# A change to a kernel

A Trainium2 kernel in Tile. Each change is traced through the code before it is run; then its result is given, and at the end why.

## The inputs

From the reference program:

~~~python
D_MODEL = 1024
BATCH = 1
SEQ = 512
DEPTH = 2
DEC_BATCH = 1
DEC_SEQ = 32
PAST_LEN = 128
CHUNK = 64
N_MEM = 256
BRANCH = 2 * D_MODEL
MIX_W = 3 * D_MODEL // 2
MEM_W = D_MODEL // 2
MEM_HEADS = 4
MEM_HD = MEM_W // MEM_HEADS
RW_HD = 64
RW_HEADS = MIX_W // RW_HD
LORA = 64
RW_PROJ = 3 * MIX_W + 2 * LORA
RW_IN = RW_PROJ + MEM_W + BRANCH
DF_HD = 64
DF_HEADS = MIX_W // (2 * DF_HD)
DF_VD = 2 * DF_HD
DF_IN = 3 * MIX_W + MEM_W + BRANCH
Q_BLOCK = 128
N_RWKV = (DEPTH + 1) // 2
N_DIFF = DEPTH // 2
EPS = 1e-6
GN_EPS = 64e-5
NEG_INF = -1e30
kernel_name = 'hybrid_rwkv7_diffattn_stream_step'
~~~

The reference program's inputs, by name, type and shape:

~~~text
x_prompt: float32 [1, 512, 1024]
mem_prompt: float32 [1, 256, 1024]
x_sample: float32 [1, 32, 1024]
state_rwkv: float32 [1, 1, 24, 64, 64]
state_shift: float32 [1, 1, 4736]
cache_k: float32 [1, 1, 128, 12, 128]
cache_v: float32 [1, 1, 128, 12, 128]
cache_mem_k: float32 [2, 1, 256, 4, 128]
cache_mem_v: float32 [2, 1, 256, 4, 128]
norm_w: float32 [2, 1024]
mem_norm_w: float32 [2, 1024]
w_mem_k: float32 [2, 1024, 512]
w_mem_v: float32 [2, 1024, 512]
w_out: float32 [2, 2048, 1024]
final_norm_w: float32 [1024]
rw_in: float32 [1, 1024, 7296]
rw_mu: float32 [1, 4736]
rw_w0: float32 [1, 1536]
rw_w_up: float32 [1, 64, 1536]
rw_a0: float32 [1, 1536]
rw_a_up: float32 [1, 64, 1536]
rw_k_k: float32 [1, 1536]
rw_k_a: float32 [1, 1536]
rw_r_k: float32 [1, 24, 64]
rw_ln_w: float32 [1, 1536]
rw_ln_b: float32 [1, 1536]
df_in: float32 [1, 1024, 7168]
df_lq1: float32 [1, 64]
df_lk1: float32 [1, 64]
df_lq2: float32 [1, 64]
df_lk2: float32 [1, 64]
df_subln: float32 [1, 128]
~~~

## The kernel

This version passes the check below. Parts that the changes do not touch are left out, as marked.

~~~python
import math
from contextlib import ExitStack
from itertools import chain, islice
import concourse.bass as bass
import concourse.tile as tile
from concourse import mybir
from concourse.masks import make_identity
F32 = mybir.dt.float32
F32R = mybir.dt.float32r
BF16 = mybir.dt.bfloat16
I32 = mybir.dt.int32
AF = mybir.ActivationFunctionType
ALU = mybir.AluOpType
AX = mybir.AxisListType
P = 128
D = 1024
KT = D // P
TP = 512
TS = 32
T = TP + TS
TH = T // 2
NS = 16
MIXW = 1536
NPAIR = MIXW // P
NMEM = 256
MH = 4
# ... lines 27 to 31 left out
QB, KB = 2, 1
# ... lines 33 to 35 left out
SGB = 2
HNB = 3
NGATED = 4
MADE = 6
# ... lines 40 to 80 left out
OUT_ORDER = [0, 1, 2, 3, 4, 5, 6, 7, 8, 9, 10, 12, 13, 14, 15, 11]
# ... lines 82 to 87 left out
ZW = 9 * P
# ... lines 89 to 94 left out
class Trunk:
    def __init__(self, ctx, tc, a, outs):
        self.ctx, self.tc, self.nc, self.a, self.o = ctx, tc, tc.nc, a, outs
    def pool(self, name, bufs, space=None, ctx=None, side=None):
        kw = {"reuse_waits": "tile", "side": side} if space is None else {"space": space}
        return (ctx or self.ctx).enter_context(self.tc.tile_pool(name=name, bufs=bufs, **kw))
    def order(self, later, first):
# ... lines 102 to 124 left out
        for src, n in rows:
# ... lines 126 to 128 left out
    def columns(self, par, name, pool=None, tag="m"):
        src, n = par
        out = self.c.tile([P, n], F32, name=name)
        ps = (pool or self.psm).tile([P, 512], F32, tag=tag, name="ps_par")
# ... lines 133 to 159 left out
    def consts_rwkv(self, c):
# ... lines 161 to 182 left out
        for c0, n, base in ((0, 4, 0), (4, 1, -2)):
            nc.gpsimd.iota(t4[:, c0 : c0 + n], pattern=[[-4, n], [-1, 2], [0, 64]], base=base, channel_multiplier=1,
# ... lines 185 to 199 left out
        for at, w in ((64, 1.0), (96, -2.0), (98, 1.0), (100, 1.0)):
            cl2 = c.tile([NCL * NBLK, 1], F32, name=f"cl{at}")
            self.ve.tensor_scalar(cl2[:], cl[:], float(at), None, ALU.is_ge)
# ... lines 203 to 212 left out
        self.nlam = self.c.tile([P, 1], F32, name="nlam")
# ... lines 214 to 218 left out
        nc.gpsimd.memset(self.q20[:], 1.0)
        nc.gpsimd.memset(self.uz[:].bitcast(F32), 0.0)
        nc.gpsimd.memset(self.rr[:].bitcast(F32), 0.0)
    def pads(self, t):
        for c0 in (1024 + 32, 1024 + 96):
            self.nc.gpsimd.memset(t[:, c0 : c0 + 32], 0.0)
    def load(self, src, c0):
        h = KT // 2
# ... lines 227 to 233 stand in the diff
        if self.made:
            return self.made.pop(0)
        w, todo = self.split(self.early.pop(0) if self.early else self.load(src, c0))
        for fn, _ in todo:
            fn()
# ... lines 239 to 247 stand in the diff
    def split(self, raw):
        hi = self.wp.tile([P, KT, P], F32R, tag="whi", name="whi", bufs=2)
        lo = self.wp.tile([P, KT, P], F32R, tag="wlo", name="wlo", bufs=2)
        todo = []
        for q in range(2):
            k = slice(q * KT // 2, (q + 1) * KT // 2)
            todo.append((lambda k=k, q=q: self.ae.copy(hi[:, k], raw[q][:]), 0.0))
            todo.append((lambda k=k, q=q: self.ve.tensor_tensor(lo[:, k], raw[q][:], hi[:, k].bitcast(F32), ALU.subtract),
                         LATER))
        return (hi, lo), todo
    def put_off(self, fn, us=0.0):
        self.later.append((fn, us))
        return fn
    def until(self, fn):
        while any(f is fn for f, _ in self.later):
            self.later.pop(0)[0]()
    def some(self, room):
# ... lines 265 to 267 left out
        if self.later and 0 < self.later[0][1] <= room and self.place_no > self.acted + 1:
            fn, us = self.later.pop(0)
            fn()
        if self.later and self.later[0][1] == 0:
            self.later.pop(0)[0]()
            self.acted = self.place_no
        return us
    def gemm(self, blocks, xs, evac, cols=T, parts=2):
        nc = self.nc
        h = cols // parts
        n = len(blocks)
        for s in range(parts):
            ps = self.psg.tile([P, 512], F32, tag="g", name="ps_g")
            out = ps[:, :h]
            v = slice(s * h, s * h + h)
            for b, ((hi, lo), (xh, xl)) in enumerate(zip(blocks, xs)):
                for k in range(KT):
                    self.te.matmul(out, hi[:, k, :], xh[:, k, v], start=(b == 0 and k == 0), stop=False)
                    self.te.matmul(out, hi[:, k, :], xl[:, k, v], start=False, stop=False)
                    self.te.matmul(out, lo[:, k, :], xh[:, k, v], start=False, stop=(b == n - 1 and k == KT - 1))
            evac(out, v)
    def proj(self, src, c0, evac):
        self.gemm([self.weights(src, c0)], [(self.hh, self.hl)], evac)
        self.used()
    def steps(self, w, evac):
        for v in (slice(0, TH), slice(TH, T)):
            if len(self.open) > 1:
                self.until(self.open.pop(0))
            ps = self.psg.tile([P, 512], F32, tag="g", name="ps_g")
            for k in range(KT):
                for t, x in ((0, self.hh), (0, self.hl), (1, self.hh)):
                    self.te.matmul(ps[:, :TH], w[t][:, k, :], x[:, k, v], start=k == 0 and x is self.hh and t == 0,
                                             stop=k == KT - 1 and t == 1)
                    if k == KT - 1 and t == 1:
                        self.open.append(evac(ps[:, :TH], v))
# ... lines 303 to 306 left out
    def inputs(self):
        a, w36, w12 = self.a, NPROJ - 1, 12
        w = a["rw_in"][0]
        self.ordered = True
        with ExitStack() as ctx:
# ... lines 312 to 322 left out
            def keys(*ks):
# ... lines 324 to 347 left out
            self.ident = self.c.tile([P, P], F32, name="ident")
# ... lines 349 to 360 left out
            rb, hs = two[:, :NMEM], two[:, NMEM : 2 * NMEM].rearrange("p (k t) -> p k t", k=KT)
            pk = [self.psg.tile([P, 512], F32, tag="g", name="ps_g") for _ in range(3)]
            pk.append(self.psx.tile([P, 512], F32, tag="x", name="ps_x"))
# ... lines 364 to 366 left out
            src, out = self.mem_source(0, 0)
# ... lines 368 to 378 left out
            def key(k):
# ... lines 380 to 400 left out
            def turned(k):
                ps = ps_t[k] = self.psc.tile([P, 512], F32, tag="c", name="ps_t")
                for i in range(4):
                    self.te.transpose(ps[:, i * P : i * P + P], xp[i][:, k * P : k * P + P], self.ident[:])
# ... lines 405 to 495 left out
    def shifted(self, j, tag, bufs, w=None):
        p = self.rp
        raw = self.raw0[0]
        self.raw0.reverse()
        made = {}
        def evac(ps, v):
# ... lines 502 to 505 left out
        def tail():
            self.ae.copy(self.shc[:, :, j : j + 1], raw[:, TP : T + 1 : TS].unsqueeze(2))
            made["out"] = p.tile([P, T], F32, tag=tag, name=tag, bufs=bufs)
# ... lines 509 to 548 left out
    def rw_prep(self, st, rkv):
# ... lines 550 to 577 left out
        def turned(q, s, dst, bias):
            h = slice(s * TH, s * TH + TH)
            ps = self.psm.tile([P, 512], F32, tag="m", name="ps_wa")
            self.te.matmul(ps[:, :TH], uh[:, q, :], self.lora[q][:, h], start=True, stop=False)
            self.te.matmul(ps[:, :TH], uz[:, q, :], self.lora[q][:, h], start=False, stop=True)
            self.ae.activation(dst[:, h], ps[:, :TH], AF.Tanh, bias=col(bias), scale=0.5)
# ... lines 584 to 635 left out
        for q, c0, n in ((0, 0, TP), (1, TP, TS)):
# ... lines 637 to 683 left out
        ps = [self.psm.tile([P, 512], F32, tag="m", name="ps_ats") for _ in range(2)]
# ... lines 685 to 709 left out
        ps = self.psm.tile([P, 512], F32, tag="m", name="ps_bts")
# ... lines 711 to 765 left out
    def rw_at(self, st):
        at, ats, sc2 = st["at"], st["ats"], st["sc2"]
# ... lines 768 to 775 left out
    def rw_merge(self, st):
        at, p = st["at"], self.rb2
# ... lines 778 to 785 left out
        ps = self.psx.tile([P, 512], F32, tag="x", name="ps_w1")
# ... lines 787 to 793 left out
        ps = self.psx.tile([P, 512], F32, tag="x", name="ps_w2")
# ... lines 795 to 800 left out
    def place(self, st, c):
        at, ats, sv, bt = (st[n] for n in ("at", "ats", "sv", "bt"))
        e = c % 2
        zs, ro = (self.H[1], self.H[0]) if e == 0 else (self.H[0], self.H[1])
        A = [at[:, e, f, c // 2] if c < 8 else ats[:, f] for f in (1 - e, e)]
        return e, zs, ro, A, sv[c // 4][:, c % 4, :], bt[c // 4][:, c % 4, :]
    def rw_values(self, st):
        avz, H = self.avz, self.H
        for sets in (((0, 8),), ((1, 3, 5, 7), (2, 4, 6))):
            yield
            ps = [self.psm.tile([P, 4, P], F32, tag="m", name=f"ps_v{cs[0]}") for cs in sets]
            for j in range(len(sets[0])):
                for h in range(2):
                    for q, cs in zip(ps, sets):
                        if j < len(cs):
                            _, zs, ro, A, cv, _ = self.place(st, cs[j])
# ... lines 817 to 821 left out
    def outputs(self, st, cs, ps, i):
        for h in range(2):
            for c in cs:
                _, _, ro, A, cv, _ = self.place(st, c)
# ... lines 826 to 831 left out
        ps = self.psc.tile([P, 4, P], F32, tag="c", name="ps_c")
# ... lines 833 to 865 left out
    def rw_sample(self, st):
# ... lines 867 to 871 left out
        ps = self.psm.tile([P, 4, P], F32, tag="m", name="ps_si")
        self.te.transpose(ps[:, 0, :], sl[:], self.ident[:])
# ... lines 874 to 881 left out
        ps = self.psx.tile([P, 4, P], F32, tag="x", name="ps_yc")
# ... lines 883 to 887 left out
    def lam_in(self):
        t = self.lamt = self.rk0.tile([P, 10, 64], F32, tag="gsq", name="lam", bufs=1)
        for j, n in enumerate(("df_lq1", "df_lk1", "df_lq2", "df_lk2")):
            self.se.dma_start(t[:, j, :], self.a[n].to_broadcast([P, 64]))
    def lam_out(self):
# ... lines 893 to 896 left out
        self.ve.scalar_tensor_tensor(self.nlam[:], ls[:, 1:2], -LAM_INIT, ls[:, 0:1], ALU.add, ALU.subtract)
    def shift_out(self):
        ps = self.psm.tile([P, 512], F32, tag="m", name="ps_sh")
        so = self.ma.tile([2 * NPROJ, P], F32, name="sho")
        self.te.transpose(ps[: 2 * NPROJ, :P], self.shc[:].rearrange("p q j -> p (q j)"), self.ident[:])
        self.ae.copy(so[:], ps[: 2 * NPROJ, :P])
        for q, n in ((0, 3), (1, 9)):
            self.se.dma_start(self.o[n][0, 0].rearrange("(j p) -> j p", p=P), so[q * NPROJ : q * NPROJ + NPROJ, :])
    def state_out(self, S, dst):
        nc, p = self.nc, self.rk0
        ps = self.psm.tile([P, 4, P], F32, tag="m", name="ps_so")
        self.te.transpose(ps[:, 0, :], S[:], self.ident[:])
        so = p.tile([P, 64], F32, tag="so", name="so", bufs=1)
        for h in range(2):
# ... lines 911 to 919 stand in the diff
            if not self.ordered:
                return gated()
            done.append(self.put_off(gated, 0.43))
            return gated
        done = []
        def get():
            self.until(done[-1])
            return sg
        return sg, get, evac
    def gate(self, src, c0):
        self.gates += 1
        sg, _, evac = self.gate_evac(self.gates)
        self.proj(src, c0, evac)
        return sg
    def dest(self, g, sg):
        return self.o1[g] if self.o1 else sg
    def put(self, g, t):
        self.out.add(g)
        if not self.o1:
            self.se.dma_start(self.oscr[g // 8][:, g % 8, :], t[:])
    def rw_finish(self, st):
# ... lines 941 to 959 left out
        for q, c0, n in ((0, 0, TP), (1, TP, TS)):
            ps = (self.psm if q else self.psx).tile([P, 512], F32, tag="m" if q else "x", name="ps_y")
            if q == 0:
                for i in range(4):
                    self.te.transpose(ps[:, i * P : i * P + P], yt[:, i, :], self.ident[:])
            else:
                self.te.transpose(ps[:, :P], yt[:, 4, :], self.ident[:])
            self.ve.scalar_tensor_tensor(bv[:, c0 : c0 + n], ps[:, :n], self.lnw[:, pr : pr + 1], bv[:, c0 : c0 + n],
                                         ALU.mult, ALU.add)
        yield
        sg = st["gate"]()
        self.ve.scalar_tensor_tensor(sg[:], sg[:], 0.5, bv[:], ALU.mult, ALU.mult)
        self.put(pr, sg)
    def mem_tiles(self):
        return [self.mp.tile([P, KT, NMEM], F32R, name=n) for n in ("mmh", "mml")]
    def mem_split(self, i, k, mo, mh, ml):
        for j, t in enumerate(mo, k):
# ... lines 977 to 1004 left out
        ps = ps_pool.tile([P, 512], F32, tag=ps_tag, name="ps_mkt")
# ... lines 1006 to 1023 left out
    def mem_kv(self, i, mh, ml, kind, ps_pool, ps_tag):
        src, out = self.mem_source(i, kind)
# ... lines 1026 to 1035 left out
    def mem_block(self, i, kind, h, mh, ml, w, out, ps_pool, ps_tag):
# ... lines 1037 to 1039 left out
        ps = self.psg.tile([P, 512], F32, tag="g", name="ps_g")
        for k in range(KT):
            for u, x in ((0, mh), (0, ml), (1, mh)):
                end = k == KT - 1 and u == 1
# ... lines 1044 to 1050 left out
    def softmax(self, ps, n, p, pt=None):
# ... lines 1052 to 1063 left out
    def query_evac(self, p, bufs=1):
        q = p.tile([P, T], F32, tag="mq", name="mq", bufs=bufs)
        return q, lambda ps, v: self.ae.mul(q[:, v], ps, P ** -0.5)
    def mem_steps(self, st, i, h, p, two):
# ... lines 1068 to 1071 left out
        def values():
            mv = p.tile([P, 2, P], F32, tag="mhv", name="mhv", bufs=two)
            cv = p.tile([P, 2, P], F32, tag="cmv", name="cmv", bufs=two)
            self.se.dma_start(mv[:], self.mem[i, 1][h][:].rearrange("p (j c) -> p j c", j=2))
            self.se.dma_start(cv[:], a["cache_mem_v"][i, 0, :, h, :].rearrange("(j p) d -> p j d", p=P))
            return mv, cv
        self.se.dma_start(ct[:], a["cache_mem_k"][i, 0, :, h, :].rearrange("(j p) d -> p j d", p=P))
        self.se.dma_start(mk[:], self.mem[i, 0][h][:])
        if two > 1:
            mv, cv = values()
        yield
        ck = p.tile([P, NMEM], F32, tag="cmk", name="cmk")
        ps = self.psm.tile([P, 512], F32, tag="m", name="ps_ck")
        for j in range(2):
            self.te.transpose(ps[:, j * P : j * P + P], ct[:, j, :], self.ident[:])
        self.ae.copy(ck[:], ps[:, :NMEM])
        groups, made = ((0, 1), (2, 3), (4,)), []
        def scores(tiles):
            ps = self.psm.tile([P, 512], F32, tag="m", name="ps_mm")
            for u, t in enumerate(tiles):
# ... lines 1092 to 1098 left out
            pt = p.tile([P, 2, NMEM], F32, tag="mp", name="mp", bufs=2)
# ... lines 1100 to 1102 left out
            made.append((tiles, pt, rs))
        def weighted():
            tiles, pt, rs = made[-1]
# ... lines 1106 to 1108 left out
        def turned(tiles, pt, _):
            k = len(tiles)
            ps = self.psm.tile([P, 512], F32, tag="m", name="ps_mt2")
            for j in range(2):
                for u in range(k):
                    c = (j * k + u) * P
                    self.te.transpose(ps[:, c : c + P], pt[:, u, j * P : j * P + P], self.ident[:])
            c, d = tiles[0] * P, P - TS if tiles[0] == 4 else 0
            self.ae.copy(pT[:, :, c : c + k * P - d], ps[:, : 2 * k * P].rearrange("p (j c) -> p j c", j=2)[:, :, d:])
# ... lines 1118 to 1123 left out
        if two == 1:
            mv, cv = values()
        pT = p.tile([P, 2, T], F32, tag="mpT", name="mpT")
        turned(*made[0])
        yield
        scores(groups[2])
        yield
        weighted()
        yield
        turned(*made[1])
        yield
        turned(*made[2])
# ... lines 1136 to 1144 stand in the diff
        self.put(12 + h, g)
    def fetch(self, p, g):
        hi = p.tile([P, T], F32R, name=f"hi{g}")
        if self.o1:
            op, tag = self.lows.get(g, (p, f"lo{g}"))
            return hi, op.tile([P, T], F32R, tag=tag, name=f"lo{g}"), self.o1[g][:]
        lo = p.tile([P, T], F32R, name=f"lo{g}")
        t = lo[:].bitcast(F32)
        self.se.dma_start(t, self.oscr[g // 8][:, g % 8, :])
        return hi, lo, t
    def gated(self, g, hi, lo, t):
        self.ae.copy(hi[:], t)
        (self.nc.gpsimd if g % 2 and self.o1 else self.ve).tensor_tensor(lo[:], t, hi[:].bitcast(F32), ALU.subtract)
        return hi, lo
    def put_split(self, tiles):
        hi, lo, t = tiles
        self.put_off(lambda: self.ae.copy(hi[:], t))
        self.last_split = self.put_off(lambda: self.ve.tensor_tensor(lo[:], t, hi[:].bitcast(F32), ALU.subtract), LATER)
    def w_out_blocks(self, i):
        w = self.a["w_out"][i]
        todo = [(0, 0), (1, 0), (0, 1), (1, 1)] + [(k, q) for k in range(2, KT) for q in range(2)]
        return [(w[q * D : (q + 1) * D, :], k * P) for k, q in todo]
    def w_out(self, i, p, order, consume, extra=None, o=None):
        came, o = [], o or {}
        left = [g for g in order if g not in o]
        def fetch(n=1):
            while left and len(came) < n and (self.o1 or left[0] in self.out):
                g = left.pop(0)
                came.append((g, self.fetch(p, g)))
        def ahead(n):
            for _ in range(n):
                fetch()
                if came:
                    g, t = came.pop(0)
                    o[g] = self.gated(g, *t)
                    fetch(depth)
        depth = 4 if self.o1 else NGATED
        fetch(depth)
        half = [[g for g in order if g // 8 == q] for q in range(2)]
        units = [(k, q, half[q][4 * j : 4 * j + 4], j == 1) for q in range(2) for j in range(2) for k in range(2)]
        units += [(k, q, half[q], True) for k in range(2, KT) for q in range(2)]
        ws, ps = {}, {}
        halves = [slice(0, TH), slice(TH, T)]
        def products():
            for k, q, gs, last in units:
                if (k, q) not in ws:
                    ws[k, q] = self.weights(None, 0)
                hi, lo = ws[k, q]
                ahead(len([g for g in gs if g not in o]))
                if q == 0 and k not in ps:
                    pool, tag = (self.psc, "c") if k == 1 else (self.psg, "g")
                    ps[k] = [pool.tile([P, 512], F32, tag=tag, name="ps_g") for _ in range(2)]
                end = q == 1 and last
                for vs in [halves] if k < 2 else [[v] for v in halves]:
                    for j, g in enumerate(gs):
                        if k < 2 and (j + k) % 2 == 0:
                            ahead(1)
                        if end and extra is not None and j == len(gs) // 2:
                            extra(k, vs)
                        for v in vs:
                            out = ps[k][v.start // TH][:, :TH]
                            wh, wl = hi[:, g % 8, :], lo[:, g % 8, :]
# ... lines 1207 to 1227 left out
        ps = self.psx.tile([P, 512], F32, tag="x", name="ps_n")
# ... lines 1229 to 1238 left out
    def layer0(self, mem):
# ... lines 1240 to 1242 left out
        self.o1 = None
        self.oscr = [self.dp.tile([P, KT, T], F32, name=f"oscr{q}") for q in range(2)]
        mctx, rctx = ExitStack(), self.rctx
        with ExitStack() as ctx:
# ... lines 1247 to 1267 left out
            def go(kind, pr):
                if kind == "rsq":
                    self.rsqrt(self.r20[:], self.q20[:], self.rk0, "nt")
                elif 0 <= pr < NPAIR:
# ... lines 1272 to 1274 left out
                    if (kind, pr) not in run:
                        it = run[kind, pr] = self.rw_prep(sts[pr], rkv[pr]) if kind == "prep" else make[kind](sts[pr])
# ... lines 1277 to 1298 left out
            def add_mems(i, kind, hl):
                src, out = self.mem_source(i, kind)
# ... lines 1301 to 1304 left out
            mems, came, made = [{} for _ in range(MH)], [], {}
# ... lines 1306 to 1336 left out
            def stream():
                raws = [self.load(*b[:2]) for b in blocks[:2]]
# ... lines 1339 to 1341 left out
                for i, (_, _, make) in enumerate(blocks):
                    wt, todo = wt
# ... lines 1344 to 1378 left out
            self.zr.append(self.rb2.tile([P, ZW], F32, name="zr2"))
# ... lines 1380 to 1384 left out
            self.at.append(self.rb2.tile([P, 2, 2, 4, 2, 64], F32, name="at2"))
# ... lines 1386 to 1399 left out
            for pr in range(NPAIR):
# ... lines 1401 to 1446 left out
                if pr + 3 == NPAIR:
# ... lines 1448 to 1453 left out
                    early = self.pool("wo0e", 1, ctx=mctx, side="right")
# ... lines 1455 to 1464 left out
        with ExitStack() as ctx:
# ... lines 1466 to 1476 left out
            def residual(k, vs):
                if vs[0].start == 0:
                    rows(k + 1)
                for v in vs:
                    ps = self.psm.tile([P, 512], F32, tag="m", name="ps_x")
                    o = v.start // P * P
                    for c in range(o, v.stop, P):
                        t = min(c, T - P) - o
                        self.te.transpose(ps[:, t : t + P], xs[k][:, c // P, :], self.ident[:])
                    self.ae.copy(self.x1[:, k, v], ps[:, v.start - o : v.stop - o])
            def consume(k, ps, v):
# ... lines 1488 to 1490 left out
                if k > 1:
                    next(again, None)
            rows(0)
            self.ahead = after[2:] + [(self.a[n][1], h * P) for n in ("w_mem_k", "w_mem_v") for h in range(MH)] + self.blocks1()
            wout, ahead = self.w_out(0, p, OUT_ORDER, consume, residual, made)
            def both():
                yield from main
                for _ in range(2):
                    self.early.append(self.load(*self.ahead.pop(0)))
# ... lines 1500 to 1502 left out
            def fill2(n):
                for i in range(n):
                    next(both, None)
                    if i % 6 == 5:
                        self.some(LATER)
            for kind, n in TAIL:
                if kind == "split":
                    ahead(1)
# ... lines 1511 to 1513 left out
            for _ in both:
                pass
            while self.later:
                self.later.pop(0)[0]()
            self.ordered = False
            rs = self.token_rms((sums,), p)
            kv = chain(*(self.mem_kv(1, mh, ml, kind, self.psm, "m") for kind in range(2)))
            next(kv)
            pr = [self.psc.tile([P, 512], F32, tag="c", name="ps_r") for _ in range(2)]
            for i in range(5):
                n = P if i < 4 else TS
                dg = p.tile([P, P], F32, tag="dg", name="dg", bufs=2)
                self.ve.tensor_scalar(dg[:], self.ident[:], rs[:, i : i + 1], None, ALU.mult)
                c = i % 4 * P
                self.te.matmul(pr[i // 4][:, c : c + n], self.ones[:], dg[:, P - n :], start=True, stop=True)
            for k in range(KT):
                h = p.tile([P, T], F32, tag="hn", name="hn", bufs=HNB)
                for q, c, n in ((0, 0, TP), (1, TP, TS)):
                    self.ve.scalar_tensor_tensor(h[:, c : c + n], self.x1[:, k, c : c + n], self.nw[1][:, k : k + 1],
                                                   pr[q][:, :n], ALU.mult, ALU.mult)
                self.ae.copy(self.hh[:, k, :], h[:])
                nc.gpsimd.tensor_tensor(self.hl[:, k, :], h[:], self.hh[:, k, :].bitcast(F32), ALU.subtract)
                next(kv, None)
            for _ in kv:
                pass
        mctx.close()
        self.kctx.close()
    def blocks1(self):
# ... lines 1542 to 1554 stand in the diff
        w = a["df_in"][0]
        op = self.pool("o1", 1)
        self.o1 = [op.tile([P, T], F32, tag=f"og{g}", name=f"og{g}") for g in range(16)]
        order, made = list(range(8)) + [12, 13, 14, 15, 8, 9, 10, 11], {}
        self.lows = {g: (op, f"og{order[i - 2]}") for i, g in enumerate(order) if i > 1}
        with ExitStack() as ctx:
            with ExitStack() as c2:
                self.dfp = p = self.pool("df", 1, ctx=c2)
                m1 = c2.enter_context(ExitStack())
                mp = self.pool("mem1a", 1, ctx=m1, side="right")
                nlam = self.nlam
# ... lines 1566 to 1571 stand in the diff
                        r = slice(64 - 64 * m, P - 64 * m)
                        nc.gpsimd.memset(t[r, m, :].bitcast(F32), 0.0)
                pe, early = [], iter(order[:MADE])
                def aside():
                    if pe:
                        made.update({g: self.gated(g, *self.fetch(pe[0], g)) for g in islice(early, 2)})
                def free():
                    m1.close()
                    pe.append(self.pool("wo1e", 1, ctx=ctx, side="right"))
                self.groups(w, p, mp, nlam, aside, free)
# ... lines 1582 to 1586 left out
            rows = [P] * 4 + [TS]
            def transposed(s, pool, tag, tiles=range(5)):
                for i in tiles:
                    ps = pool[i].tile([P, 512], F32, tag=tag[i], name="ps_f")
                    for k in range(4):
                        c = min(i * P, T - P)
                        self.te.transpose(ps[:, k * P : k * P + P], self.x1[:, 4 * s + k, c : c + P], self.ident[:])
                    yield i, slice(P - rows[i], P), ps
            def consume(k, ps, v):
                x = self.x1[:, k, v]
                if k == KT - 1:
                    cuts = (TH, 3 * P, TP, T) if v.start else (0, TH)
# ... lines 1599 to 1602 left out
                    if not v.start:
                        pn.append(begun((0, 1), self.psx, "x"))
                        pn.append(begun((2, 3, 4), self.psc, "c"))
# ... lines 1606 to 1609 left out
                if k == 3 and v.start:
                    for i, n, pf in transposed(0, [self.psm] * 5, "mmmmm"):
                        self.ve.tensor_tensor(ys[i][n, :512], pf[n, :], fw[n, :512], ALU.mult)
            last = p.tile([P, T], F32, name="last")
            rs, invd, epsd = (p.tile([P, n], F32, name=f"fr{i}") for i, n in enumerate((5, 1, 5)))
# ... lines 1615 to 1617 left out
            def begun(tiles, pool, tag):
                ps = pool.tile([P, 512], F32, tag=tag, name="ps_n")
                self.te.matmul(ps[:, : len(tiles)], self.ones[:], epsd[:, : len(tiles)], start=True, stop=False)
                for j, i in enumerate(tiles):
# ... lines 1622 to 1624 left out
            def finish(tiles):
                ps = pn.pop(0)
                for j, i in enumerate(tiles):
                    c = min(i * P, T - P)
                    self.te.matmul(ps[:, j : j + 1], last[:, c : c + P], invd[:], start=False, stop=i == tiles[-1])
                v = slice(tiles[0], tiles[-1] + 1)
                self.rsqrt(rs[:, v], ps[:, : len(tiles)], p, f"tm_t{tiles[0]}")
                for i, n, pf in transposed(1, [self.psm, self.psm, self.psc, self.psm, self.psg], "mmcmg", tiles):
# ... lines 1633 to 1636 left out
            for _ in self.w_out(1, p, order, consume, o=made)[0]:
                pass
        self.hctx.close()
    def block(self, w, c0, evac, pieces=()):
        pieces, steps = list(pieces), self.steps(self.weights(w, c0), evac)
        for i in range(6 * KT):
            while pieces and pieces[0][0] <= i:
                pieces.pop(0)[1]()
            next(steps)
# ... lines 1646 to 1690 stand in the diff
                st["c"] = h * P
            def query(st):
                def evac(ps, v):
                    if not v.start:
# ... lines 1695 to 1720 stand in the diff
    def cached(self, gr, n):
        h = 4 * gr["hg"]
        self.se.dma_start(gr["c" + n][:], self.a["cache_" + n][0, 0, :, h : h + 4])
    def diff_head(self, gr, j, p, nlam):
        h, o = 4 * gr["hg"] + j, self.o
        st, rows = {}, [slice(0, 64), slice(64, P)]
        def parts():
            qs = st["qs"] = self.qs[h % 2]
            qp = st["qp"] = p.tile([P, 2, T], F32R, tag="qp", name="qp", bufs=QB)
            st["kh"] = p.tile([P, 2, T], F32R, tag="kh", name="kh", bufs=QB)
            st["kz"] = self.kz[h % 2]
            def keys(ps, c):
# ... lines 1733 to 1742 stand in the diff
                    self.ae.mul(hi, ps[rows[m], :], 0.125)
                    self.ve.scalar_tensor_tensor(qp[rows[1 - m], m, c], ps[rows[m], :], 0.125, hi.bitcast(F32),
# ... lines 1745 to 1759 stand in the diff
                ps = self.psc.tile([P, 512], F32, tag="c", name="ps_s")
                c = slice(t * P, t * P + P)
                self.te.matmul(ps[:, :n], st["qp"][:, m, c], st["kh"][:, m, :n], start=True, stop=False)
                self.te.matmul(ps[:, :n], st["qp"][:, m, c], st["kz"][:, m, :n], start=False, stop=True)
                self.ve.memset(ps[:64, n - 64 : n], -1e30)
                S.append(ps[:, :n])
            pt, rs = self.softmax(S, n, p)
            self.combine(pt, rs, n, nlam)
            st["pt", t] = pt
        def probs(t):
            n = (t + 1) * P
            ps = self.psm.tile([P, 512], F32, tag="m", name="ps_aT")
            for i in range(t + 1):
                self.te.transpose(ps[:, i * P : i * P + P], st["pt", t][:, 0, i * P : i * P + P], self.ident[:])
            st["aT", t] = p.tile([P, 512], F32, tag="aT", name="aT", bufs=2)
            self.ae.copy(st["aT", t][:, :n], ps[:, :n])
        def weighted(t):
# ... lines 1777 to 1783 stand in the diff
        def steps():
            k, kh, kz = st["k"], st["kh"], st["kz"]
            for m in range(2):
                hi = kh[rows[m], m, :]
                self.ae.copy(hi, k[rows[m], :])
                self.se.dma_start(kh[rows[1 - m], m, :].bitcast(F32), hi.bitcast(F32))
                self.ve.tensor_tensor(kz[rows[m], m, :], k[rows[m], :], hi.bitcast(F32), ALU.subtract)
            if j == 0:
                self.cached(gr, "k")
            yield
            turned(k, 4)
            if j == 0:
                ps = self.psm.tile([P, 512], F32, tag="m", name="ps_ckT")
                for i in range(4):
                    self.te.transpose(ps[:, i * P : i * P + P], gr["ck"][:, i, :], self.ident[:])
                self.ae.copy(gr["ckT"][:, :, :P], ps[:].rearrange("p (j c) -> p j c", j=4))
            self.ae.copy(gr["ckT"][:, j, P:], k[:, TP:])
            yield
            scores(0)
            yield
            scores(1)
            yield
            ps = self.psm.tile([P, 512], F32, tag="m", name="ps_sc")
            self.te.matmul(ps[:, : P + TS], st["qs"][:], gr["ckT"][:, j, :], start=True, stop=True)
            for m in range(2):
                self.ae.copy(gr["ssb"][32 * j : 32 * j + 32, m, :], ps[m * TS : m * TS + TS, : P + TS])
            probs(0)
# ... lines 1811 to 1821 stand in the diff
            scores(2)
            probs(1)
            yield
            weighted(0)
            yield
            scores(3)
            yield
            probs(2)
# ... lines 1830 to 1838 left out
        return parts, steps()
    def diff_end(self, gr, nlam):
        hg, p, ssb, vs, ss, o = gr["hg"], self.dfp, gr["ssb"], gr["vs"], gr["ss"], self.o
        _, srs = self.softmax([ssb[:, m, :] for m in range(2)], P + TS, p, ssb)
        self.combine(ssb, srs, P + TS, nlam)
        for i, n in ((0, 10), (1, 11)):
            self.se.dma_start(o[n][0, 0, :, 4 * hg : 4 * hg + 4, :], vs[:, i])
        self.ve.tensor_scalar(ss[:, 1, :], ss[:, 0, :], 1.0 / P, EPS, ALU.mult, ALU.add)
        self.rsqrt(ss[:, 2, :], ss[:, 1, :], p, "nt16")
        ps = self.psm.tile([P, 512], F32, tag="m", name="ps_saT")
        self.te.transpose(ps[:, :P], ssb[:, 0, :P], self.ident[:])
        self.te.transpose(ps[:TS, P : 2 * P], ssb[:, 0, P:160], self.ident[:])
        aT = p.tile([P, 512], F32, tag="aT", name="aTs", bufs=2)
        self.ae.copy(aT[:, :P], ps[:, :P])
        self.ae.copy(aT[:TS, P : 2 * P], ps[:TS, P : 2 * P])
        yield
        po = self.psx.tile([P, 512], F32, tag="x", name="ps_os")
        for j in range(4):
            rj = slice(32 * j, 32 * j + 32)
            self.te.matmul(po[rj, :P], aT[:, rj], gr["cv"][:, j, :], start=True, stop=False,
                             tile_position=(0, 32 * j))
        for j in range(4):
            rj = slice(32 * j, 32 * j + 32)
            self.te.matmul(po[rj, :P], aT[:TS, P + 32 * j : P + 32 * j + 32], vs[:, 1, j, :], start=False, stop=True,
                             tile_position=(0, 32 * j))
        os_ = p.tile([P, P], F32, tag="os", name="os")
        self.ve.tensor_copy(os_[:], po[:, :P])
# ... lines 1866 to 1873 left out
        self.te.transpose(psT[:, :P], os_[:], self.ident[:])
# ... lines 1875 to 1877 left out
        while True:
            j, sg = ask
            on = gr["on"][j]
            for t in range(4):
                self.ve.tensor_scalar(on[:, t, :], on[:, t, :], ss[:, 2, 4 * j + t : 4 * j + t + 1], None, ALU.mult)
            ps = self.psm.tile([P, 512], F32, tag="m", name="ps_oT")
            for t in range(4):
                self.te.transpose(ps[:, t * P : t * P + P], on[:, t, :], self.ident[:])
            g = self.dest(4 * hg + j, sg)
            self.ve.scalar_tensor_tensor(g[:, :TP], ps[:], self.subs, sg[:, :TP], ALU.mult, ALU.mult)
            self.ve.tensor_tensor(g[:, TP:], oT[:, 32 * j : 32 * j + 32], sg[:, TP:], ALU.mult)
            ask = yield
    def combine(self, pt, rs, n, nlam):
        nc = self.nc
        self.ve.tensor_tensor(rs[:, 1:2], rs[:, 1:2], nlam, ALU.mult)
        self.ve.tensor_scalar(pt[:, 1, :n], pt[:, 1, :n], rs[:, 1:2], None, ALU.mult)
        self.ve.scalar_tensor_tensor(pt[:, 0, :n], pt[:, 0, :n], rs[:, 0:1], pt[:, 1, :n], ALU.mult, ALU.add)
    def run(self):
        PS = bass.MemoryType.PSUM
        self.dp = self.pool("scr", 1, space=bass.MemoryType.DRAM)
        self.psg = self.pool("psg", 3, space=PS)
        self.psm = self.pool("psm", 2, space=PS)
        self.psx = self.pool("psx", 1, space=PS)
        self.psc = self.pool("psc", 2, space=PS)
        self.mem, self.out = {}, set()
        self.ordered, self.later, self.open = False, [], []
        self.place_no = self.acted = 0
        nc = self.nc
        self.te, self.ve, self.ae, self.se = (Queue(self, e) for e in (nc.tensor, nc.vector, nc.scalar, nc.sync))
# ... lines 1907 to 1909 left out
        self.hh = hp.tile([P, KT, T], F32R, name="hh")
        self.hl = hp.tile([P, KT, T], F32R, name="hl")
        self.wp = self.pool("w", 1)
        gp = self.pool("gate", 1)
        self.sg2, self.gates = gp.tile([P, SGB * T], F32, name="sg2"), 0
        self.sg = [self.sg2[:, i * T : i * T + T] for i in range(SGB)]
        self.rctx = ExitStack()
        self.rb = self.pool("rwb", 1, ctx=self.rctx)
        self.zr = [self.rb.tile([P, ZW], F32, name=f"zr{i}") for i in range(2)]
        self.at = [self.rb.tile([P, 2, 2, 4, 2, 64], F32, name=f"at{i}") for i in range(2)]
        self.svs = [self.rb.tile([P, 1, P], F32, name=f"svs{i}") for i in range(2)]
        self.avz = self.rb.tile([P, 2, 5, P], F32, name="avz")
        self.bv = [self.rb.tile([P, T], F32, name=f"bv{i}") for i in range(2)]
        self.kctx = ExitStack()
        self.rk0 = self.pool("rwk", 1, ctx=self.kctx, side="right")
# ... lines 1925 to 1931 stand in the diff
        self.layer1()
def tile_kernel(tc, *args):
    with ExitStack() as ctx:
        Trunk(ctx, tc, dict(zip(_INS, args)), args[len(_INS):]).run()
_INS = ['x_prompt', 'mem_prompt', 'x_sample', 'state_rwkv', 'state_shift', 'cache_k', 'cache_v', 'cache_mem_k',
        'cache_mem_v', 'norm_w', 'mem_norm_w', 'w_mem_k', 'w_mem_v', 'w_out', 'final_norm_w', 'rw_in', 'rw_mu', 'rw_w0',
        'rw_w_up', 'rw_a0', 'rw_a_up', 'rw_k_k', 'rw_k_a', 'rw_r_k', 'rw_ln_w', 'rw_ln_b', 'df_in', 'df_lq1', 'df_lk1',
# ... lines 1939 to 1942 left out
def kernel(**inputs):
# ... lines 1944 to 1948 left out
    for name in _INS:
        v = _np.ascontiguousarray(inputs[name])
        arrays[f"in_{name}_dram"] = v
        args.append(nc.dram_tensor(f"in_{name}_dram", v.shape, mybir.dt.from_np(v.dtype), kind="ExternalInput").ap())
    for i, shape in enumerate(_OUTS):
        args.append(nc.dram_tensor(f"out_{i}_dram", shape, F32, kind="ExternalOutput").ap())
# ... lines 1955 to 1957 left out
    return tuple(r.results[0][f"out_{i}_dram"] for i in range(len(_OUTS)))
~~~

## The check

Each version is built for the chip and then run in the instruction-level simulator with its race detector on. The run must end, and the outputs must be finite and agree with the reference within bounds. A version can fail by a data race, a semaphore race, a deadlock, NaN or inf, wrong values, a read of memory that it has not written, or a refusal by the build. The simulator fills memory that was never written with NaN and refuses most reads of bytes that still belong to an earlier tile. Tile gives a tile its slot at its first write; tiles of one tag take their slots in the order in which the code first writes them, while other ready work may be reordered; a deadlock over slots is found when the kernel is built.

## Change 1, to the kernel above

~~~diff
--- before.py
+++ after.py
@@ -227,7 +227,11 @@
         raws = []
         for q in range(2):
             raw = self.wp.tile([P, h, P], F32, tag="raw", name="raw", bufs=RAWS)
-            self.se.dma_start(raw[:], src[q * h * P : (q + 1) * h * P, c0 : c0 + P].rearrange("(k p) c -> p k c", p=P))
+            if isinstance(c0, tuple):
+                k, c = 2 * c0[0] + q, c0[1]
+                self.se.dma_start(raw[:], src[k * P : k * P + P, c : c + 4 * P].rearrange("p (j c) -> p j c", c=P))
+            else:
+                self.se.dma_start(raw[:], src[q * h * P : (q + 1) * h * P, c0 : c0 + P].rearrange("(k p) c -> p k c", p=P))
             raws.append(raw)
         return raws
     def weights(self, src, c0):
@@ -239,9 +243,11 @@
         return w
     def used(self):
         if self.early:
-            w, todo = self.split(self.early.pop(0))
+            raws = self.early.pop(0)
+            w, todo = self.split(raws)
             for fn, _ in todo:
                 fn()
+            self.raws = [*self.raws[-1:], raws]
             self.made.append(w)
         if self.ahead:
             self.early.append(self.load(*self.ahead.pop(0)))
@@ -911,9 +917,9 @@
             hc = slice(64 * h, 64 * h + 64)
             self.ae.copy(so[hc, :], ps[hc, 0, hc])
         self.se.dma_start(dst.rearrange("h v k -> (h v) k"), so[:])
-    def gate_evac(self, n):
+    def gate_evac(self, n, sg=None):
         nc = self.nc
-        sg = self.sg[n % SGB]
+        sg = self.sg[n % SGB] if sg is None else sg
         def evac(ps, v):
             self.ae.activation(sg[:, v], ps, AF.Tanh, scale=0.5)
             gated = lambda: self.ve.scalar_tensor_tensor(sg[:, v], sg[:, v], 1.0, ps, ALU.add, ALU.mult)
@@ -1136,9 +1142,8 @@
         yield
         sg = st["gate"]()
         g = self.dest(12 + h, sg)
-        pool, tag = (self.psm, "m") if self.ordered else (self.psg, "g")
         for c0, n, val in ((0, TP, mv), (TP, TS, cv)):
-            po = pool.tile([P, 512], F32, tag=tag, name="ps_mo")
+            po = self.psm.tile([P, 512], F32, tag="m", name="ps_mo")
             for j in range(2):
                 self.te.matmul(po[:, :n], val[:, j, :], pT[:, j, c0 : c0 + n], start=j == 0, stop=j == 1)
             self.ve.scalar_tensor_tensor(g[:, c0 : c0 + n], sg[:, c0 : c0 + n], 0.5, po[:, :n], ALU.mult, ALU.mult)
@@ -1542,13 +1547,17 @@
         w = self.a["df_in"][0]
         cols = []
         for hg in range(3):
-            for h in range(4 * hg, 4 * hg + 4):
-                cols += [MIXW + h * P, h * P, 2 * MIXW + h * P]
+            cols += [(b, 2 * MIXW + 4 * hg * P) for b in range(KT // 2)]
             g = [3 * MIXW + 512 + h * P for h in range(4 * hg, 4 * hg + 4)]
+            for j in range(4):
+                h = 4 * hg + j
+                cols += [MIXW + h * P, h * P]
+                if hg < 2 or j == 1:
+                    cols.append(g[j - (hg == 2)])
             if hg < 2:
-                q, m = ([c + h * P for h in (2 * hg, 2 * hg + 1)] for c in (3 * MIXW, 3 * MIXW + 512 + MIXW))
-                g = [g[0], q[0], g[1], g[2], q[1], g[3], m[0], m[1]]
-            cols += g
+                cols += [c + h * P for c in (3 * MIXW, 3 * MIXW + 512 + MIXW) for h in (2 * hg, 2 * hg + 1)]
+            else:
+                cols += g[1:]
         return [(w, c) for c in cols] + self.w_out_blocks(1)
     def layer1(self):
         nc, a, o = self.nc, self.a, self.o
@@ -1566,6 +1575,10 @@
                 self.qs = [p.tile([P, P], F32, name=f"qs{i}") for i in range(2)]
                 for t in self.qs:
                     nc.gpsimd.memset(t[:], 0.0)
+                self.hs = mp.tile([P, KT, TS], F32, name="hs")
+                for k in range(0, KT, 2):
+                    nc.gpsimd.tensor_tensor(self.hs[:, k : k + 2], self.hh[:, k : k + 2, TP:].bitcast(F32),
+                                            self.hl[:, k : k + 2, TP:].bitcast(F32), ALU.add)
                 self.kz = [p.tile([P, 2, T], F32R, name=f"kz{i}") for i in range(2)]
                 for t in self.kz:
                     for m in range(2):
@@ -1646,45 +1659,80 @@
         self.used()
         for _, fn in pieces:
             fn()
+    def values(self, w, hg, p, pieces):
+        pools = [(self.psg, "g")] * 3 + [(self.psc, "c")] * 2
+        ps = [pool.tile([P, 512], F32, tag=tag, name="ps_vt") for pool, tag in pools]
+        for b in range(KT // 2):
+            todo = list(pieces[b])
+            hi, lo = self.weights(w, None)
+            raws = self.raws[0]
+            flat = [t[:].rearrange("p k c -> p (k c)") for t in (hi, lo)]
+            for u in range(2):
+                for j in range(4):
+                    o = slice(32 * j, 32 * j + 32)
+                    self.te.matmul(ps[4][o, :P], self.hs[:, 2 * b + u, :], raws[u][:, j, :], start=b == 0 and u == 0,
+                                   stop=b == KT // 2 - 1 and u == 1, tile_position=(0, 32 * j))
+            order = [(u, t) for u in range(2) for t in range(4)]
+            if b == KT // 2 - 1:
+                order.sort(key=lambda x: x[1])
+                vt = p.tile([P, 4, 4, P], F32, tag="vt", name="vt")
+                vs = p.tile([TS, 2, 4, P], F32, tag="vs", name="vs")
+                for j in range(4):
+                    self.ae.copy(vs[:, 1, j, :], ps[4][32 * j : 32 * j + 32, :P])
+            for n, (u, t) in enumerate(order):
+                while todo and todo[0][0] <= 3 * n:
+                    todo.pop(0)[1]()
+                k, c = 2 * b + u, slice(t * P, t * P + P)
+                wh, wl = (x[:, u * 512 : u * 512 + 512] for x in flat)
+                for x, y in ((self.hh, wh), (self.hl, wh), (self.hh, wl)):
+                    self.te.matmul(ps[t][:], x[:, k, c], y, start=k == 0 and x is self.hh and y is wh,
+                                   stop=k == KT - 1 and y is wl)
+                if k == KT - 1:
+                    self.ae.copy(vt[:, t], ps[t][:].rearrange("p (j c) -> p j c", c=P))
+                    self.se.dma_start(self.o[5][0, 0, c, 4 * hg : 4 * hg + 4, :], vt[:, t])
+            self.used()
+            for _, fn in todo:
+                fn()
+        return vt, vs
     def groups(self, w, p, mp, nlam, aside, free):
-        late = []
+        step = lambda it, *at: [(i, lambda: next(it, None)) for i in at]
+        during = [[]] * 4
         for hg in range(3):
-            gr = self.diff_group(hg, p)
+            gr = self.diff_group(hg, p, *self.values(w, hg, p, during))
             heads = [self.diff_head(gr, j, p, nlam) for j in range(4)]
-            sgs, fins, prev = [], [], None
-            step = lambda it, *at: [(i, lambda: next(it, None)) for i in at]
-            def gate(c0, pieces):
+            prev, end = None, self.diff_end(gr, nlam)
+            fin = lambda j, at, end=end, hg=hg: (at, lambda: end.send((j, self.o1[4 * hg + j])))
+            def gate(c0, pieces, sg=None):
                 self.gates += 1
-                sg, _, evac = self.gate_evac(self.gates)
+                sg, _, evac = self.gate_evac(self.gates, sg)
                 self.block(w, 3 * MIXW + 512 + c0, evac, pieces)
                 return sg
             for j, (parts, it) in enumerate(heads):
-                h = 4 * hg + j
-                before = step(prev, 10, 20, 30, 40, 45) if j else late
-                k, q, v = parts()
-                self.block(w, MIXW + h * P, k, before)
+                h, own = 4 * hg + j, hg < 2 or j == 1
+                k, q = parts()
+                dense = hg == 2 and j in (1, 3)
+                self.block(w, MIXW + h * P, k, step(prev, *((4, 10, 16, 22, 28, 34, 42) if dense else (10, 20, 30, 40, 45)))
+                           if j else ())
                 if not j and hg == 2:
                     free()
                 next(it)
-                self.block(w, h * P, q, step(prev, 6, 18, 30, 42) if j else ())
+                self.block(w, h * P, q, (step(prev, *((6, 14, 22, 32, 42) if dense else (6, 18, 30, 42))) if j else [])
+                           + ([] if own else step(it, 44)))
                 if j:
                     aside()
                 if j == 3 and hg < 2:
                     mem = [self.mem_turn(1, 2 * hg + i, mp) for i in range(2)]
                     for _ in range(2):
                         next(mem[0][1])
-                self.block(w, 2 * MIXW + h * P, v, step(it, 6, 16, 28, 40))
+                if own:
+                    g = h - (hg == 2)
+                    gate(g * P, step(it, 6, 16, 28, 40), self.o1[g][:])
                 prev = it
-            end = self.diff_end(gr, nlam)
-            fin = lambda j, at: (at, lambda: end.send((j, sgs[j])))
-            g0 = 4 * hg * P
-            sgs.append(gate(g0, step(prev, 10, 20, 30, 40, 45)))
             if hg == 2:
-                sgs.append(gate(g0 + P, step(prev, 6, 18, 30, 42)))
+                gate(9 * P, step(prev, 6, 14, 22, 30, 38, 46), self.o1[9][:])
                 aside()
-                sgs.append(gate(g0 + 2 * P, step(end, 2, 10, 18) + [fin(0, 22), fin(1, 36)]))
-                sgs.append(gate(g0 + 3 * P, [fin(2, 16)]))
-                fin(3, 0)[1]()
+                gate(10 * P, step(prev, 6, 14, 22, 30, 38, 46), self.o1[10][:])
+                gate(11 * P, step(end, 4, 14, 24) + [fin(0, 30), fin(1, 36), fin(2, 42), fin(3, 99)], self.o1[11][:])
                 break
             (st0, m0), (st1, m1) = mem
             for st, h in ((st0, 2 * hg), (st1, 2 * hg + 1)):
@@ -1695,26 +1743,24 @@
                         st["q"], st["evac"] = self.query_evac(mp)
                     st["evac"](ps, v)
                 return evac
-            self.block(w, 3 * MIXW + st0["c"], query(st0), step(m0, 2) + step(prev, 6, 18, 30, 42))
-            sgs.append(gate(g0 + P, step(end, 8, 20, 44)))
-            sgs.append(gate(g0 + 2 * P, [fin(0, 8)] + step(m0, 14, 14, 28, 28) + step(m1, 30, 30) + [fin(1, 38)]))
-            self.block(w, 3 * MIXW + st1["c"], query(st1), step(m0, 4, 14, 14) + step(m1, 20) + step(m0, 28, 40))
-            sgs.append(gate(g0 + 3 * P, [fin(2, 10)] + step(m1, 22, 22, 36, 36)))
-            sg0 = gate(MIXW + st0["c"], [fin(3, 10)])
+            self.block(w, 3 * MIXW + st0["c"], query(st0), step(m0, 2) + step(prev, 10, 20, 30, 40, 45))
+            self.block(w, 3 * MIXW + st1["c"], query(st1),
+                       step(prev, 6) + step(m0, 10, 10) + step(prev, 18) + step(m0, 24, 24) + step(prev, 30, 42) + step(m0, 46))
+            sg0 = gate(MIXW + st0["c"], step(end, 8, 20) + step(m0, 24, 24, 34) + step(end, 40) + step(m1, 44, 44))
             st0["gate"] = lambda sg0=sg0: sg0
-            sg1 = gate(MIXW + st1["c"], step(m0, 8) + step(m1, 16, 26, 26, 38))
+            sg1 = gate(MIXW + st1["c"], step(m0, 6) + [fin(0, 12)] + step(m0, 16) + step(m1, 20, 24, 24) + [fin(1, 30)]
+                       + step(m1, 36, 36))
             st1["gate"] = lambda sg1=sg1: sg1
-            late = step(m1, 8, 22)
+            during = [[fin(2, 0)] + step(m1, 6, 12, 12), [fin(3, 0)] + step(m1, 6, 12), step(m1, 0), []]
     def mem_turn(self, i, h, p):
         st = {}
         it = self.mem_steps(st, i, h, p, 1)
         return st, it
-    def diff_group(self, hg, p):
-        a, gr = self.a, {"hg": hg, "on": []}
+    def diff_group(self, hg, p, vt, vs):
+        gr = {"hg": hg, "on": [], "vt": vt, "vs": vs}
         gr["ck"] = p.tile([P, 4, P], F32, tag="ck", name="ck")
         gr["cv"] = p.tile([P, 4, P], F32, tag="cv", name="cv")
         gr["ckT"] = p.tile([P, 4, P + TS], F32, tag="ckT", name="ckT")
-        gr["vs"] = p.tile([TS, 2, 4, P], F32, tag="vs", name="vs")
         gr["ssb"] = p.tile([P, 2, 160], F32, tag="ssb", name="ssb")
         gr["ss"] = p.tile([P, 3, 16], F32, tag="oss", name="oss")
         return gr
@@ -1733,10 +1779,6 @@
                 if not c.start:
                     st["k"] = p.tile([P, T], F32, tag="k", name="k", bufs=KB)
                 self.ae.copy(st["k"][:, c], ps)
-            def values(ps, c):
-                if not c.start:
-                    st["v"] = p.tile([P, T], F32, tag="v", name="v", bufs=KB)
-                self.ae.copy(st["v"][:, c], ps)
             def queries(ps, c):
                 for m in range(2):
                     hi = qp[rows[m], m, c]
@@ -1745,15 +1787,14 @@
                                                    ALU.mult, ALU.subtract)
                     if c.start:
                         self.ae.mul(qs[rows[m], m * TS : m * TS + TS], ps[rows[m], TH - TS :], 0.125)
-            return keys, queries, values
+            return keys, queries
         def turned(x, n):
-            t = p.tile([P, 4, P], F32, tag="kt" if n == 4 else "vt", name="kt" if n == 4 else "vt", bufs=n - 3)
+            t = p.tile([P, 4, P], F32, tag="kt", name="kt")
             ps = self.psm.tile([P, 512], F32, tag="m", name="ps_kv")
             for i in range(4):
                 self.te.transpose(ps[:, i * P : i * P + P], x[:, i * P : i * P + P], self.ident[:])
             self.ae.copy(t[:], ps[:].rearrange("p (j c) -> p j c", j=4))
             self.se.dma_start(o[n][0, 0, :, h, :].rearrange("(i p) d -> p i d", p=P), t[:])
-            return t
         def scores(t):
             n, S = (t + 1) * P, []
             for m in range(2):
@@ -1777,7 +1818,7 @@
             aT, ot = st["aT", t], st["ot"]
             po = self.psx.tile([P, 512], F32, tag="x", name="ps_o")
             for i in range(t + 1):
-                self.te.matmul(po[:, :P], aT[:, i * P : i * P + P], st["vt"][:, i, :], start=i == 0, stop=i == t)
+                self.te.matmul(po[:, :P], aT[:, i * P : i * P + P], gr["vt"][:, i, j, :], start=i == 0, stop=i == t)
             self.ve.tensor_copy(ot[:, t, :], po[:, :P])
             jk = p.tile([P, P], F32, tag="jk", name="jk", bufs=2)
             self.ae.activation(jk[:], ot[:, t, :], AF.Square, accum_out=gr["ss"][:, 0, 4 * j + t : 4 * j + t + 1])
@@ -1811,11 +1852,9 @@
             yield
             if j == 0:
                 self.cached(gr, "v")
-            st["vt"] = turned(st["v"], 5)
             ps = self.psm.tile([P, 512], F32, tag="m", name="ps_kvs")
-            for i, x in enumerate((k, st["v"])):
-                self.te.transpose(ps[:, i * P : i * P + P], x[:, T - P :], self.ident[:])
-            self.ae.copy(gr["vs"][:, :, j, :], ps[P - TS :, :256].rearrange("p (j c) -> p j c", j=2))
+            self.te.transpose(ps[:, :P], k[:, T - P :], self.ident[:])
+            self.ae.copy(gr["vs"][:, 0, j, :], ps[P - TS :, :P])
             st["ot"] = p.tile([P, 4, P], F32, tag="ot", name="ot", bufs=4)
             gr["on"].append(st["ot"])
             yield
@@ -1925,7 +1964,7 @@
         self.q20, self.r20 = (self.rk0.tile([P, NS + 10], F32, name=f"q20{i}") for i in range(2))
         self.yt = [self.rk0.tile([P, 5, P], F32, name="yt1")]
         self.bv.append(self.rk0.tile([P, T], F32, name="bv3"))
-        self.early, self.made, self.ahead = [], [], []
+        self.early, self.made, self.ahead, self.raws = [], [], [], []
         self.mctx = ExitStack()
         self.mp = self.pool("mem0", 1, ctx=self.mctx)
         self.layer0(self.inputs())
~~~

### Trace

1. Hunks in order.
- `load`: a tuple `c0` selects row tile `2*c0[0]+q` and 512 columns; tag `raw`.
- `used`: keeps the last two raw pairs in `self.raws`.
- `gate_evac`: optional `sg`.
- `mem_steps`: `ps_mo` always in psm.
- `blocks1`: new column order.
- `layer1`: new `hs` [128,8,32] in `mp`.
- `values`: 3 psg and 2 psc banks, tiles `vt`, `vs`, output `o[5]`.
- `groups`: new piece positions; gates written into `o1`.
- `diff_group`, `diff_head`: `vt` and `vs` come from `values`; tag `v` is gone.
- `run`: `self.raws` starts empty.

2. Layout of a tuple block. For b=0, q=0 the DMA reads rows 0..127 and columns c..c+511 into raw[128,4,128]; q=1 reads rows 128..255. `split` puts raw 0 in `hi[:, :4]` and raw 1 in `hi[:, 4:]`. Flattened, `u * 512 : u * 512 + 512` is row tile 2b+u. At b=3, u=1 that is row tile 7, rows 896..1023. The product `x[:, k, c]`.T @ `y` is [128 tokens, 512 columns], one bank. Closed.

3. Does `self.raws[0]` match the block that `weights` pops? `whi` has 2 slots. In `w_out` two weights, (0,0) and (1,0), are live at once, so held plus made is 2, and each pop is paired with one `used`. After `used` of block n, made is [n+1, n+2] and raws is [n+1, n+2]; block n+1 then takes raws[0]. The `used` calls of `w_out` and `mem_kv` are left out, but the two-slot count supports the pairing. Closed on that count.

4. Raw slots now live longer: block n+2's raws are read by PE in block n+2, after later loads are written in code. Can this cycle? `RAWS` is left out. A later load waits for those fp32 matmuls, which need only `hs`, their raws (already loaded) and a psc bank. Their inputs never include the waiting load, for 4, 6 or 8 slots. Closed as far as dataflow goes.

5. Sample values. `hs` is written by gpsimd from `hh` and `hl` in SBUF, read bitcast as F32; no PSUM operand. `hs[:, 2b+u, :]` (M=32) against `raws[u][:, j, :]` (N=128) goes to `ps[4][32j:32j+32]` with `tile_position=(0, 32 * j)`. Four groups share a bank in four quadrants. The Trainium skill's PSUM page says the clear of `first_mm` covers bank × written quadrants, so the four starts at b=0, u=0 do not clear each other, and that column tiles may share a bank. The stop is b=3, u=1; the `vs` copies follow it. `mp` closes in `free()`, after hg=2's `values`. Closed.

6. Prompt values. Each of banks ps[0..3] holds one group: start at k=0 on (hh, wh), stop at k=7 on `wl`. At b=3 the stable sort gives (0,0),(1,0),(0,1), ..., (1,3), so each t gets k=6 then k=7 and only then the copy. `vt[:, t]` is [128,4,128]; the DMA to `o[5][0,0,c,4hg:4hg+4,:]` has the same shape. `weighted` reads `vt[:, i, j, :]`: token tile i, head j, the old `st["vt"][:, i, :]`. Every element is written. Closed.

7. Banks held during `values`: 5 of 8. The pieces there are `fin` (psm), and m1 steps (psm, including `ps_mo` now). None of the printed pieces asks for psg or psc. Closed by the `ps_mo` change.

8. Column order against use. hg=0: 4 tuples; K, Q, G four times; q0, q1, m0, m1. `groups` consumes values, then K, Q, gate per head, then st0, st1, sg0, sg1. hg=2: j=1 appends `g[0]`=8 and `gate(g*P)` has g=9-1=8; then 9, 10, 11. All agree.

9. Head steps. The old total is 1+4+5+4=14. New, hg<2: the same 14, with the last head's 5+4 in the two query blocks. hg=2: head 0 has 1+1+7+5=14; head 1 has 1+4+5+4; head 2 has 1+1+7+5; head 3 has 1+1+6+6. All are 14. The tag `k` has one slot: its last printed read is step 6 (`ps_kvs`), which in the dense case runs at i=22, and the next key evacuation is at i=23. Step 2 at i=44 of a query block reads `k` and, for head 0, `gr["ck"]`. Closed.

10. `diff_end`: 3 steps before the first `fin`, as before, at 8, 20, 40 (hg<2) or 4, 14, 24. The old `end` is bound by default arguments, so `during` sends to the right generator. It reads `vs` in sg0, before `values` rewrites it. All 14 head steps precede its first step.

11. Memory steps. Old m0: 2+1+4+5+1=13; new 2+1+5+3+2=13. Old m1: 2+1+4+4+2=13; new 2+5+3+2+1=13. In the passing code step 12 runs before `st0["gate"]` exists, so the gate is read in step 13; here sg0 is set before steps 12 and 13. For m1 the gate exists before step 8.

12. Tag `mq` has one slot. st1's query is evacuated at i=23 of its block. Counting back from step 13, `scores(groups[2])` is step 9, and m0 has done only 3+2=5 steps by then; step 9 comes at i=24 of sg0. Does st1's write wait on something behind it? The first write waits for step 9's matmul on PE. The two `ps_g` of st1 stay held, sg0's first half takes the third psg slot, and at i=24 the pieces run before the second half asks for a fourth. Step 9 needs psm and the old `mq`; the psm tiles before it come from m0, prev and end, none of which reads the new `mq`. No data cycle.

13. A cycle would arise if ScalarE ran strictly in code order: the blocked `ae.mul` would hold back copies that free psm. `Queue` is left out. `self.ordered = False` is set before layer 1. In the old schedule m1's `ck` copy (tag `cmk`, one slot) stood in st1's query block at 20, after m0's steps 8 and 9, so it tests no such wait. `self.ordered = False` speaks for free order in layer 1 and leaves step 12 a delay. Some risk remains.

14. Gates in `o1`. `evac` writes both halves, 0..271 and 272..543, of `o1[g]`; `fin` reads `sg` and writes `g` at identical addresses, elementwise. `lows` reuses og0..og3 for g=2..5 in `aside`, after `fin` of group 1's last heads inside hg=2's `values`. sg0 and sg1 take consecutive `gates` numbers, so different halves of `sg2`.

15. Space per partition: `vt` 8192 replaces 4096+2176, `hs` adds 1024; growth is 2944 bytes. The total cannot be formed from the printed lines.

16. Weighing. Values, counts and bank use agree. The riskiest access is st1's `mq` write ahead of m0's step 9. `self.ordered = False`, and the pieces at i=24 coming before the fourth psg tile, leave it without a cycle. The next risks are a slot deadlock under an unseen ordering rule and the space growth. The forecast is a pass.

Verdict before the run: it passes the check (chance of passing: 77 in 100).

### Result

The version passed the check.

## Why change 1 passed

A near version read memory that it had not written, or went out of bounds:

~~~text
RuntimeError: Attempt to read data for sbuf tensor og11_12343 (id: 1159) accessed memory that's potentially conflicting with
  - hi9_10680 (line 1152, 
~~~

From that version to this one:

~~~diff
--- before.py
+++ after.py
@@ -1733,5 +1733,5 @@
                 aside()
                 gate(10 * P, step(prev, 6, 14, 22, 30, 38, 46), self.o1[10][:])
-                gate(11 * P, step(end, 4, 14, 24) + [fin(0, 30), fin(1, 36), fin(2, 42), fin(3, 47)], self.o1[11][:])
+                gate(11 * P, step(end, 4, 14, 24) + [fin(0, 30), fin(1, 36), fin(2, 42), fin(3, 99)], self.o1[11][:])
                 break
             (st0, m0), (st1, m1) = mem
~~~

The easiest break is head 11's finish. Its gate is built in `self.o1[11][:]`, and `fin(3, …)` sends `self.o1[4 * hg + j]`, the same tile, which `diff_end` reads as `sg[:, :TP]` and `sg[:, TP:]`. `block` runs a piece when `pieces[0][0] <= i`, before `next(steps)`, for i from 0 to 47. By 8 × 3 products per half, the second half's last product and its `evac` fall at i = 47.

With `fin(3, 47)` the finish is written ahead of that `evac`, so columns 272 to 543 of og11 are read with no write before them. The bytes still belonged to `hi9`, the tile the message names beside `og11`. That 47 became 99 is the only difference between the versions. Since 99 is never reached in the loop, the piece runs in `for _, fn in pieces: fn()`, after all 48 steps and `self.used()`.

`fin(0, 30)`, `fin(1, 36)` and `fin(2, 42)` read og8, og9 and og10, finished by earlier blocks. The kernel before the change called `fin(3, 0)[1]()` after the whole gate block. The deciding rule comes from the code's loop and from the checker's refusal of another tile's bytes; Tile can order a read only after writes already issued in the code.

The trace in hindsight. The forecast was right, but its reasons skip the risk that the near run exposes. Step 14 compares the addresses of `evac` and `fin` and never places `fin(3, 99)` against the second-half `evac`; step 10 places only the three `diff_end` steps. The counts in steps 8, 9, 11, 12 and 15 recompute. The pairing in step 3, `RAWS` in step 4, the order through `Queue` in step 13 and the total in step 15 rested on left-out lines. The pass settles for the checker that neither space nor a slot cycle stops the build; it settles nothing about the chip.

To carry over. When a gate is written directly into the tile that a consumer piece reads, and pieces are interleaved by step number, check that the consumer runs after the last half's evacuation. A piece numbered with the final step still runs before it.
